# A change to a kernel

A Trainium2 kernel in raw Bass. Each change is traced through the code before it is run; then its result is given, and at the end why.

## The inputs

From the reference program:

~~~python
D_MODEL = 1024
BATCH = 1
SEQ = 512
DEPTH = 1
DEC_BATCH = 8
DEC_SEQ = 4
PAST_LEN = 4096
PAGE_SIZE = 128
S5_WIDTH = D_MODEL // 2
S5_GROUP = 16
S5_GROUPS = S5_WIDTH // S5_GROUP
S5_STATE = 64
MLA_HEADS = 8
QK_NOPE = 64
QK_ROPE = 32
V_DIM = 64
Q_LORA = 384
KV_LORA = 256
ROPE_BASE = 10000.0
Q_BLOCK = 128
D_FF = 2816
NORM_EPS = 1e-6
IN_WIDTH = S5_WIDTH + Q_LORA + KV_LORA + QK_ROPE + 2 * D_MODEL
SPLITS = (S5_WIDTH, S5_WIDTH + Q_LORA, S5_WIDTH + Q_LORA + KV_LORA,
          S5_WIDTH + Q_LORA + KV_LORA + QK_ROPE, S5_WIDTH + Q_LORA + KV_LORA + QK_ROPE + D_MODEL)
kernel_name = "hybrid_s5_mla_macaron_step"
~~~

The reference program's inputs, by name, type and shape:

~~~text
x_prompt: float32 [1, 512, 1024]
x_sample: float32 [8, 4, 1024]
cache_latent: float32 [1, 320, 128, 256]
cache_k_rope: float32 [1, 320, 128, 32]
state_ssm_re: float32 [1, 8, 32, 64]
state_ssm_im: float32 [1, 8, 32, 64]
page_table: int32 [8, 32]
g_ffn1: float32 [1, 1024]
w_ffn1_gate: float32 [1, 1024, 2816]
w_ffn1_up: float32 [1, 1024, 2816]
w_ffn1_down: float32 [1, 2816, 1024]
g_mix: float32 [1, 1024]
w_in: float32 [1, 1024, 3232]
s5_a_re: float32 [1, 32, 64]
s5_a_im: float32 [1, 32, 64]
s5_log_dt: float32 [1, 32]
s5_b_re: float32 [1, 32, 64, 16]
s5_b_im: float32 [1, 32, 64, 16]
s5_c_re: float32 [1, 32, 16, 64]
s5_c_im: float32 [1, 32, 16, 64]
s5_d: float32 [1, 32, 16]
w_glu: float32 [1, 512, 512]
b_glu: float32 [1, 512]
w_a_out: float32 [1, 512, 1024]
g_q: float32 [1, 384]
w_uq: float32 [1, 384, 8, 96]
g_kv: float32 [1, 256]
w_uk: float32 [1, 256, 8, 64]
w_uv: float32 [1, 256, 8, 64]
w_b_out: float32 [1, 512, 1024]
w_out: float32 [1, 1024, 1024]
g_ffn2: float32 [1, 1024]
w_ffn2_gate: float32 [1, 1024, 2816]
w_ffn2_up: float32 [1, 1024, 2816]
w_ffn2_down: float32 [1, 2816, 1024]
g_final: float32 [1024]
~~~

## The kernel

This version passes the check below. Parts that the changes do not touch are left out, as marked.

~~~python
import math
import numpy as np
import concourse.bass as bass
from concourse import mybir
FP = mybir.dt.float32
FR = mybir.dt.float32r
U32 = mybir.dt.uint32
I32 = mybir.dt.int32
ALU = mybir.AluOpType
ACT = mybir.ActivationFunctionType
AX = mybir.AxisListType
P = 128
# ... lines 13 to 16 left out
KC = D_MODEL // P
D_FF = 2816
BLOCKS = (6, 6, 6, 4)
NB = len(BLOCKS)
HEAD = 2
NLAST = BLOCKS[-1]
# ... lines 23 to 49 left out
def build(nc, a):
# ... lines 51 to 100 left out
    RX, RT, RH = 2 * KC * T4, 8 * T4, 2 * max(BLOCKS) * T4
# ... lines 102 to 110 left out
    hid_hi = inside("hid_hi", [max(BLOCKS), TOK], FR, rh, 0, RH)
    hid_lo = inside("hid_lo", [max(BLOCKS), TOK], FR, rh, max(BLOCKS) * T4, RH)
# ... lines 113 to 173 left out
    cq_hi = inside("cq_hi", [QC, TOK], FR, rs, 16384, RS)
    qparts = inside("qparts", [2, 2, TOK], FP, rs, 16384 + QC * T4, RS)
    w_ukt = inside("w_ukt", [H, KV_LORA], FP, rs, 8192, RS)
    q = at("q", [H, TOK], FP, h_at)
    kraw = at("kraw", [TOK], FP, h_at)
    ktrig = at("ktrig", [TOK], FP, h_at + T4)
    rkv = rms
    rq = inside("rq", [TOK], FP, rt, 4 * T4, RT)
    trigq = inside("trigq", [TOK], FP, rt, 5 * T4, RT)
    s_fwd = at("s_fwd", [4, 4, SEG], FP, h_at + RT - 8192)
    s_rot = inside("s_rot", [2, 4, SEG], FP, rt, 6 * T4, RT)
    n_last = inside("n_last", [2, ST, DEC_BATCH], FP, rh, 11 * T4, RH)
    s_bwd = inside("s_bwd", [4, 4, SEG], FP, rh, 11 * T4 + 1024, RH + RW)
    hprev = inside("hprev", [2, 2, 4, NC], FP, rh, 11 * T4 + 9216, RH + RW)
    newmask = inside("newmask", [DEC_BATCH * NEW], FP, rh, 0, RH)
    n_h0 = inside("n_h0", [2, ST, DEC_BATCH], FP, rh, 1024, RH)
    n_tmp = inside("n_tmp", [4, ST, DEC_BATCH], FP, rs, 32768, RS)
    qlat = inside("qlat", [LC, DEC_BATCH, HT], FP, rs, 0, RS)
    o_n = inside("o_n", [DEC_BATCH, KV_LORA], FP, rs, 8192, RS)
    kv = inside("kv", [RING, 512], FP, rs, 16384, RS + RH)
    v_new = at("v_new", [KV_LORA], FP, trig_at)
    qrep = at("qrep", [DEC_BATCH, HT], FP, trig_at + 1024)
    s_new = inside("s_new", [DEC_BATCH * NEW], FP, rw, 4096, RW)
    pt_new = inside("pt_new", [DEC_BATCH * HT], FP, rw, 5120, RW)
    kr = [at("kr%d" % i, [UJ, PAGE], FP, raw_at + 8192 + 1024 * i) for i in range(4)]
    NKR = len(kr)
    p_n = at("p_n", [2, UJ * PAGE], FP, raw_at + 12288)
    pt_n = at("pt_n", [2, UJ * P], FP, raw_at + 14336)
    NKV = 3
    def kv_place(v, page):
        f = v * UNIT % RING
        if f + UNIT <= RING:
            return f + page
        return page if page < GRP else f + page - GRP
    v_p = inside("v_p", [4, H * VD], FP, rt, 0, RT)
    k_h = [inside("k_h0", [SEQ], FP, rt, 8192, RT), inside("k_h1", [SEQ], FP, rt, 10240, RT), inside("k_h2", [SEQ], FP, rw, 14720, RW)]
    w_uk = inside("w_uk", [LC, H * NOPE], FP, rt, 12288, RT)
    diag = inside("diag", [2, P], FP, rt, 16384, RT)
    w_uv = inside("w_uv", [LC, H * VD], FP, rw, 0, RW)
    p_p = inside("p_p", [2, SEQ], FP, rw, 0, RW)
    pt_p = inside("pt_p", [2, SEQ], FP, rw, 4096, RW)
    o_t = inside("o_t", [UC, TOK], FP, rh, 8 * T4, RH)
    NG = 3
    gate_m = inside("gate_m", [NG, TOK], FP, rw, 8192, RW)
    NA = NG + 2
    gate_a = inside("gate_a", [2, TOK], FP, rs, 2048, RS)
    gate_b = [inside("gate_b%d" % x, [KC // 2, TOK], FP, start, offset, size)
              for x, (start, offset, size) in enumerate(((rh, 8192, RH), (rx, 8 * T4, RX)))]
    z_hi = inside("z_hi", [UC, TOK], FR, rx, 0, RX)
    z_lo = inside("z_lo", [UC, TOK], FR, rx, 4 * T4, RX)
    g_hi = inside("g_hi", [UC, TOK], FR, rx, 8 * T4, RX)
    g_lo = inside("g_lo", [UC, TOK], FR, rx, 12 * T4, RX)
    a_part = inside("a_part", [KC, TOK], FP, rx, 0, RX)
    w_uv2 = inside("w_uv2", [LC, H * VD], FP, rh, 2048, RH)
    m_hi = inside("m_hi", [KC, TOK], FR, rs, 0, RS)
    o_hi = inside("o_hi", [UC, TOK], FR, rs, 8 * T4, RS)
    o_lo = inside("o_lo", [UC, TOK], FR, rs, 12 * T4, RS)
    m_lo = inside("m_lo", [KC, TOK], FR, rs, 16 * T4, RS)
    olat = inside("olat", [LC, H, NEW], FP, rs, 24 * T4, RS)
    comb = inside("comb", [256], FP, rs, 24 * T4 + 2048, RS)
    sel = inside("sel", [DEC_BATCH, HT], FP, rh, 2048 + 4096, RH)
    b_part = inside("b_part", [2, TOK], FP, rt, 4 * T4, RT)
    merged = inside("merged", [2, TOK], FP, rt, 6 * T4, RT)
    h_kept = nc.dram_tensor("h_kept", [P, KC, TOK], FP, kind="Internal").ap()
    gates = nc.dram_tensor("gates", [2 * KC, P, TOK], FP, kind="Internal").ap()
    e = nc.alloc_psum_tensor("e", [P, 4, 512], FP)
    d = nc.alloc_psum_tensor("d", [P, 2, 2, 512], FP)
    GU = [2 * n for n in BLOCKS]
    MIX = ("u0", "u1", "c0", "c1", "c2", "g0", "u2", "u3", "g1", "r", "v0", "g2", "v1", "g3")
    NGP = 4
    S_MIX = 2 * D_FF // P + NB * KC
    S_Q = S_MIX + len(MIX)
    S_G = S_Q + H // 2
    S_GLU = S_G + 2 * KC - NGP
    S_A = S_GLU + UC // 2
    S_B = S_A + KC // 2
    S_OUT = S_B + KC // 2
    S_FFN2 = S_OUT + KC
    T_Q = S_MIX + len(MIX)
    T_B = T_Q + H
# ... lines 254 to 265 stand in the diff
    ORDER = []
    for n in range(NU):
        ORDER += [("P1", n), ("P7", n)] + [("P3", n - 1)] * (n > 0) + [("P6", n), ("P2", n)] + [("P4", n - 1)] * (n > 0) + [("P5", n)]
    ORDER += [("P3", NU - 1), ("P4", NU - 1)]
    NP = len(ORDER)
    T_LAST = T_FFN2 + 2 * HEAD + NP
    AT = {x: k for k, x in enumerate(ORDER)}
    KIND = {"P1": 0, "P2": 1, "P3": 2, "P5": 3, "P6": 4, "P7": 5, "P4": 6}
    X_ORDER = (0, 5, 4, 3, 1, 2, 6)
    def tile_of(j):
        b = next(b for b in range(NB) if j < sum(BLOCKS[:b + 1]))
        j0, nb = sum(BLOCKS[:b]), BLOCKS[b]
        return j if b + 1 == NB else j0 + (j - j0) // 2 + nb // 2 * ((j - j0) % 2)
    HELD = {"A11": (0, 5), "X": (1, 6), "A12": (2, 7), "A22": (3, 9, 10), "Y": (4, 8)}
    FROM = {"P1": "A11", "P2": "A12", "P7": "X", "P6": "A11", "P3": "A12", "P4": "A22", "P5": "Y"}
    READ = {"A11": (0, 0), "A12": (0, 1), "A22": (1, 1), "X": (0, 0), "Y": (1, 0)}
    ADDED = {"X": (1, 0), "Y": (1, 1)}
    LAST_READ = {"A11": "P6", "A12": "P3", "X": "P7", "A22": "P4", "Y": "P5"}
    LAST_HELD = (("X", NU), ("A11", NU), ("A22", NU), ("Y", NU), ("X", NU + 1), ("A12", NU), ("A11", NU + 1), ("A22", NU + 1))
    def weight_block(n, row, half):
        kind, where = UNITS2[n]
        if kind == "g":
            return a["w_gu2"][2 * tile_of(where) + row][:, half * KC // 2 * P:(half + 1) * KC // 2 * P]
        b, i = where
        w = BLOCKS[0] // 2 * P
        src, c = (a["w_d2a"], half * w) if b == 0 else (a["w_d2b"], (2 * (b - 1) + half) * w)
        return src[2 * i + row][:, c:c + w]
    def held(n, x):
        return HELD[x][n % len(HELD[x])]
    def wide(n, x):
        return wr[held(n, x)][:, 0:steps(n), :]
    def landed(n, x):
        name, first = WR_IN[held(n, x)]
        return sem[name], first + 16 * (n // len(HELD[x]) + 1)
    def added(n, x):
        return sem["acc_%s%d" % (x.lower(), n % 2)], 16 * (n // 2 + 1)
    def dense(n):
        return UNITS2[n][0] == "d"
    def pair_of(n):
        return UNITS2[n][1]
    def steps(n):
        return BLOCKS[0] // 2 if dense(n) else KC // 2
    def read_last(n, x):
        sums = {"A11": [(S.s4_sum, n + 1)], "X": [(S.s2_sum, n + 1)]}
        return [after("w_lod", AT[LAST_READ[x], n] + 1)] + sums.get(x, [])
    def before(n, x):
        return n - len(HELD[x])
    def before_unit(n, kind):
        return sum(1 for m in range(n) if UNITS2[m][0] == kind)
    def bank(n, x):
        i = 3 * (n % 2) + x
        return e[:, i, 0:HALF] if i < 3 else d[:, (i - 3) // 2, (i - 3) % 2, 0:HALF]
    def hidden_steps(q):
        if q == 0:
            return AT["P7", 2], AT["P3", 1], AT["P2", 2], AT["P4", 1]
        n = UNIT_OF["g", 2 * q + 1]
# ... lines 322 to 337 stand in the diff
    assert len(SUMS_AT) == len(HI_AT) == len(LO_A_AT) == len(LO_B_AT) == NQ and len(set(BLOCKS[:-1])) == 1
    MULTIPLIED_AT = {}
    for j in range(sum(BLOCKS) - 1):
        MULTIPLIED_AT.setdefault(multiplied_at(j), []).append(j)
    L_FREE = AT["P4", UNIT_OF["d", (NB - 2, KC // 2 - 1)]]
    L_THIRD = AT["P5", NU - 1]
    W_IN = {"r": 0, "v0": 1, "v1": 2, "c0": 3, "c1": 4, "c2": 5, "u0": 6, "u1": 7, "u2": 8, "u3": 9}
    J_GLU = 2 * (2 * KC - NGP)
    J_A = J_GLU + 2 * UC
    JOBS = J_A + 2 * KC
    Y_BANK = (2, 2, 2, 0)
    def jobs(n):
        if n < 22:
            return [2 + n]
        if n < 23:
            return []
        if n < 27:
            return [J_GLU + 2 * (n - 23), J_GLU + 2 * (n - 23) + 1]
        if n < 28:
            return []
        if n < 4 * H:
            return [J_A + 2 * (n - 28), J_A + 2 * (n - 28) + 1]
        return list(range(J_POST, JOBS))
    J_POST = J_A + 8
    def new_bank(r, k):
        return d[:, 0, k, :] if r else e[:, k, :]
    def job_bank(k):
        return d[:, 0, 0, 0:HALF] if k >= J_POST and (k - J_POST) % 2 == 0 else e[:, 3, 0:HALF]
    def branch_place(r):
        return gate_a[:, r % NA, :] if r % NA < 2 else gate_m[:, r % NA - 2, :]
    def job_slot(k):
        if k < J_GLU:
            return S_G + k // 2
        return S_GLU + (k - J_GLU) // 4 if k < J_A else S_A + (k - J_A) // 4
    def ends_slot(k):
        return k + 1 == JOBS or job_slot(k + 1) != job_slot(k)
    def raw_pos(s):
        return s % 2 if S_G <= s < S_OUT else s % NRAW
    def raw_count(s):
        p = raw_pos(s)
        first = sum(1 for x in range(p, S_G, NRAW))
        two = sum(1 for x in range(S_G + p, S_OUT, 2)) if p < 2 else 0
        if s < S_G:
            return s // NRAW + 1
        if s < S_OUT:
            return first + (s - S_G) // 2 + 1
        return first + two + (s - S_OUT) // NRAW + 1
    def raw_before(s):
        if S_G + 2 <= s < S_OUT + 2:
            return s - 2
        if s == S_G or s == S_G + 1:
            return s - 2
        if s == S_OUT + 2 or s == S_OUT + 3:
            return S_G - 6 + (s - S_OUT)
        return s - NRAW
    def last_tile(s):
        if s < S_Q:
            return s
        if s < S_G:
            return T_Q + 2 * (s - S_Q) + 1
        if s < S_OUT:
            return T_B + 2 * (s - S_B) + 1
        return T_OUT + s - S_OUT
    def slot_chunks(s):
        if s < S_MIX:
            r = s
            for nb in BLOCKS:
                if r < 2 * nb:
                    return 8
                r -= 2 * nb
                if r < KC:
                    return nb
                r -= KC
        return 6 if S_Q <= s < S_G else 8
    N_FFN1, N_MIX, N_Q, N_KV, N_FFN2, N_FIN = range(6)
    SQ0 = [0, 8, 16, 19, 21, 29]
    SUM0 = [0, 7, 14, 16, 17, 24]
    def column(v):
        return (UPB + 1) * (v // UPB) + v % UPB + 1
    def halves(ap):
# ... lines 418 to 442 left out
    LATER = {"slu": ("silu_done", sum(BLOCKS)), "mul": ("hid_done", sum(BLOCKS)), "h7h": ("hidh_done", sum(BLOCKS)), "h7l": ("hidl_done", sum(BLOCKS)),
             "w_hid": ("glu_act", UC), "w_lod": ("zg_done", UC), "pr": ("tile_done", T_FFN2 + 2 * HEAD),
# ... lines 445 to 453 left out
    S = type("Sems", (), sem)
# ... lines 455 to 457 left out
    def _(sp):
        def load(dst, src, s):
            sp.dma_start(dst, src).then_inc(s, 16)
        def slot(s, src, n, free=True):
            if free:
# ... lines 463 to 480 left out
        slot(1, a["w_gu1"][1], 8, free=False)
        load(ones[:, :], a["ones"], S.ones_in)
        load(lane[:, :], a["lane"], S.ones_in)
        slot(2, a["w_gu1"][2], 8, free=False)
        slot(3, a["w_gu1"][3], 8, free=False)
# ... lines 486 to 493 left out
        def ffn_slots():
            s, g, c = 0, 0, 0
            for b, nb in enumerate(BLOCKS):
# ... lines 497 to 499 left out
                down, o = (a["w_d1a"], 0) if b == 0 else (a["w_d1b"], c - BLOCKS[0])
# ... lines 501 to 633 left out
        for i in range(2 * HEAD):
# ... lines 635 to 640 left out
        for t, n, x in sorted((7 * n + when[x], n, x) for n in range(2, NU) for x in HELD):
            weight_load(n, x)
        for m in range(KC):
# ... lines 644 to 647 left out
            sp.dma_start(wr[i][:, 0:NLAST, :], a["w_d2b"][m, :, (BLOCKS[1] + BLOCKS[2]) * P:].rearrange("p (c n) -> p c n", n=P)
# ... lines 649 to 655 left out
    def _(act):
# ... lines 657 to 706 left out
        def ffn(norm, g_next, norm_next):
            s, t, f = 0, 0, 0
            for b, nb in enumerate(BLOCKS):
# ... lines 710 to 741 left out
        def part_hi(k):
# ... lines 743 to 752 left out
            if typ == "P6":
                act.wait_ge(S.s2_sum, n + 1)
            elif typ == "P3":
# ... lines 756 to 773 left out
        def hidden_hi(q):
            act.wait_ge(*after("hvt", q + 1))
            c = q % (BLOCKS[0] // 2)
            nc.scalar.copy(h7_hi[c][:, 0:3, :], hv[:, 0:3, :]).then_inc(S.h7h, 1)
            nc.scalar.copy(h7_hi[c][:, 3:7, :], hv[:, 3:7, :]).then_inc(S.h7h, 1)
        def last_hidden_hi(i):
            if i == NLAST - 1:
                act.wait_ge(*after("mul", sum(BLOCKS)))
            else:
                act.wait_ge(*after("mul", sum(BLOCKS) - NLAST + i + 1))
# ... lines 784 to 788 left out
        def ffn2():
            s, t = S_FFN2, T_FFN2
            def product_out(k):
                typ, n = ORDER[k]
                act.wait_ge(*after("pr", k + 1))
                if not dense(n):
                    j = pair_of(n)
                    if typ == "P1":
# ... lines 797 to 801 left out
                    if typ == "P6":
                        nc.scalar.copy(upb[j % NSL][:, 0:HALF], bank(n, 0)).then_inc(S.p6_out, 1)
                    if typ == "P3":
# ... lines 805 to 825 left out
            for k, (typ, n) in enumerate(ORDER):
# ... lines 827 to 831 left out
                if typ == "P5" and not dense(n):
# ... lines 833 to 1048 left out
    def _(pool):
# ... lines 1050 to 1073 left out
        def ffn():
            t, f = 0, 0
            for b, nb in enumerate(BLOCKS):
# ... lines 1077 to 1103 left out
        def ffn2():
            for n, x in ((0, "Y"), (1, "X"), (1, "Y")):
                add_block(n, x)
            for n in range(-1, NU):
                if 2 <= n + 2 < NU:
                    add_block(n + 2, "X")
                if 2 <= n + 2 < NU:
# ... lines 1111 to 1212 left out
    def _(dve):
# ... lines 1214 to 1264 left out
        def ffn(norm, g_next, x_count):
            s, t, f = 0, 0, 0
            for b, nb in enumerate(BLOCKS):
# ... lines 1268 to 1310 left out
        def part_lo(k):
# ... lines 1312 to 1314 left out
            if k >= NP + 6:
                dve.wait_ge(*after("mul", sum(BLOCKS) - 1))
# ... lines 1317 to 1323 left out
            if typ == "P7":
                dve.wait_ge(*landed(n, "A22"))
                dve.wait_ge(*after("w_lod", AT["P1", n] + 1))
# ... lines 1327 to 1344 left out
        def multiplied(j):
            dve.wait_ge(*after("slu", j + 1))
            if j >= HEAD:
# ... lines 1348 to 1366 left out
        def hidden_lo(q, i):
            c = q % (BLOCKS[0] // 2)
# ... lines 1369 to 1381 left out
        def product_out(typ, n):
            if dense(n):
                if typ == "P1":
# ... lines 1385 to 1389 left out
                if typ == "P6":
                    add_half(n, 1, 0, bank(n, 0), -0.5, S.p6_out)
                if typ == "P5":
                    add_half(n, 1, 1, bank(n, 0), -0.5, S.c22, (S.p7_out, n + 1))
                if typ == "P3":
# ... lines 1395 to 1403 left out
            if typ == "P5":
# ... lines 1405 to 1411 left out
        def ffn2():
# ... lines 1413 to 1469 left out
            j = sum(BLOCKS) - 1
            dve.wait_ge(*after("c12", NU))
            dve.wait_ge(*after("c21", NU))
# ... lines 1473 to 1917 left out
    def _(pe):
# ... lines 1919 to 1930 left out
        def tile(s, t, pos, c0, nk, xh, xl, i_s=0, i_t=0, free=True, **kw):
            pe.wait_ge(S.lo_done, s + 1 + i_s)
            if free:
                pe.wait_ge(S.evac, t - 1 + i_t)
            products(t % 2, pos, c0, nk, xh, xl, **kw).then_inc(S.tile_done, 1)
        def column_sums(norm, bank, before=None):
# ... lines 1937 to 1961 left out
        def last_down(t):
            nb = NLAST
            def first(m):
                if m in (2, 3):
                    pe.wait_ge(*after("c12", NU - 1))
                if m == 4:
                    pe.wait_ge(*after("c21", NU - 1))
                if m == 5:
                    pe.wait_ge(*after("c11", NU))
                if m == 6:
                    pe.wait_ge(*after("c12", NU))
                if m == 7:
                    pe.wait_ge(*after("c21", NU))
# ... lines 1975 to 1995 left out
        def product(k):
            typ, n = ORDER[k]
            pe.wait_ge(*after("w_lod", k + 1))
            if n >= 2:
                older = n - 2
                if typ == "P1":
# ... lines 2002 to 2006 left out
            if typ == "P6":
                pe.wait_ge(*after("p1_out", n + 1))
            if typ == "P5":
                pe.wait_ge(S.p6_out, n + 1)
            if typ in ("P3", "P4"):
# ... lines 2012 to 2015 left out
            if dense(n):
                pe.wait_ge(*after("h7l", 2 * (BLOCKS[0] // 2) * (pair_of(n)[0] + 1)))
# ... lines 2018 to 2020 left out
            for c in range(steps(n)):
                xh, xl = (h7_hi[c][:, x, :], h7_lo[c][:, x, :]) if dense(n) else (x7_hi[:, x, c, :], x7_lo[:, x, c, :])
                for w, v in ((ws_hi, xh), (ws_hi, xl), (ws_lo, xh)):
                    ins = mm(out, w[k % NWS][:, c, :], v, start=typ in ("P1", "P2", "P7") and c == 0 and w is ws_hi and v is xh,
                             stop=c == steps(n) - 1 and w is ws_lo, skip_group_check=typ in ("P6", "P5", "P3", "P4"))
            ins.then_inc(S.pr, 1)
        def ffn2(norm, x_count, before):
# ... lines 2028 to 2030 left out
            for r in range(1, 2 * HEAD):
                tile(s + r, t + r, r % 2, 0, KC, x_hi, x_lo)
            pe.wait_ge(S.rms_done, norm + 1)
            for k in range(NP - 2):
                if ORDER[k] == ("P1", 1):
                    pe.wait_ge(S.evac, t + 2 * HEAD)
                product(k)
            last_down(E_LAST)
        def ffn(norm, x_count, before):
            s, t, f = 0, 0, 0
            for b, nb in enumerate(BLOCKS):
# ... lines 2042 to 2386 left out
def laid_out(i):
# ... lines 2388 to 2393 left out
    for n in (1, 2):
        g, u_, dn = (one["w_ffn%d_%s" % (n, w)] for w in ("gate", "up", "down"))
        out["w_gu%d" % n] = np.stack([chunks(g), chunks(u_)], 1).reshape(-1, P, D_MODEL)
        cut = BLOCKS[0] * P
# ... lines 2398 to 2479 left out
~~~

## The check

Each version is built for the chip and then run in the instruction-level simulator with its race detector on. The run must end, and the outputs must be finite and agree with the reference within bounds. A version can fail by a data race, a semaphore race, a deadlock, NaN or inf, wrong values, a read of memory that it has not written, or a refusal by the build. The simulator fills memory that was never written with NaN and refuses most reads of bytes that still belong to an earlier tile. The race detector takes semaphore waits and drains, with what follows from them, as order. Queue order serves between TensorE's matmuls and transposes, except in the row-tile case below; on another engine it does not order a compute instruction's write after an earlier compute instruction's read, whatever the distance. It also counts as data races, when nothing orders them, two engines on one PSUM bank and 32-partition quadrant, reads included; two matmuls from different row tiles of one tiling mode into one bank and quadrant; and two Pool instructions in which different Q7 cores both read or both write the same 16 partitions, the cores being counted from each operand's start partition. A wait on an engine's compute instruction covers its earlier compute instructions. Most reads of SBUF or PSUM bytes last written under another tensor's name are refused, padding included.

## Change 1, to the kernel above

~~~diff
--- before.py
+++ after.py
@@ -254,12 +254,13 @@
     T_OUT = T_B + KC
     T_FFN2 = T_OUT + KC
     E_LAST = T_FFN2 + 2 * HEAD
+    AHEAD = 3
     UNITS2 = []
     for b, nb in enumerate(BLOCKS):
         j0 = sum(BLOCKS[:b])
-        UNITS2 += [("g", j) for j in range(j0, j0 + nb) if j >= HEAD and not (b and j < j0 + 2)]
+        UNITS2 += [("g", j) for j in range(j0, j0 + nb) if j >= HEAD and not (b and j < j0 + AHEAD)]
         if b + 1 < NB:
-            UNITS2 += [("g", j) for j in range(j0 + nb, j0 + nb + 2)]
+            UNITS2 += [("g", j) for j in range(j0 + nb, j0 + nb + AHEAD)]
             UNITS2 += [("d", (b, i)) for i in range(KC // 2)]
     NU = len(UNITS2)
     UNIT_OF = {j: n for n, j in enumerate(UNITS2)}
@@ -322,16 +323,14 @@
         b = next(b for b in range(NB) if q < sum(BLOCKS[:b + 1]) // 2)
         if b and q == sum(BLOCKS[:b]) // 2:
             free = AT["P4", UNIT_OF["d", (b - 1, KC // 2 - 1)]]
-            return free - 5, free, free + 1, free + 2
-        if q == sum(BLOCKS[:b + 1]) // 2 - 1:
-            return AT["P1", n + 2], AT["P1", n + 2], AT["P3", n + 1], AT["P6", n + 2]
+            return free - 4, free - 2, free + 1, free + 3
         return AT["P7", n + 2], AT["P3", n + 1], AT["P5", n + 2], AT["P3", n + 2]
     def multiplied_at(j):
         if j < HEAD:
             return (AT["P1", 0], AT["P5", 1])[j]
         n = UNIT_OF["g", 2 * (j // 2) + 1]
-        if n + 1 < NU and UNITS2[n + 1][0] == "d":
-            return AT["P5", n + KC // 2]
+        if n + 2 < NU and UNITS2[n + 2][0] == "d" and j % 6 < 2:
+            return AT["P5", n + 1 + KC // 2]
         return AT["P5", n + 1] if n + 1 < NU else AT["P5", NU - 1]
     NQ = (sum(BLOCKS) - NLAST) // 2
     SUMS_AT, HI_AT, LO_A_AT, LO_B_AT = ({hidden_steps(q)[i]: q for q in range(NQ)} for i in range(4))
~~~

### Trace

1. The diff by hunk.
 - Hunk 1: adds `AHEAD = 3` and replaces the literal 2 in `UNITS2`, so three gate/up units of the next block precede each run of dense units.
 - Hunk 2a: `hidden_steps` for a block's first pair goes from `free - 5, free, free + 1, free + 2` to `free - 4, free - 2, free + 1, free + 3`. This touches hv, `h7_hi`, `h7_lo` and semaphores hvt, h7h, h7l.
 - Hunk 2b: the branch for a block's last pair goes, so it takes the general steps.
 - Hunk 2c: `multiplied_at` delays a pair to `AT["P5", n + 1 + KC // 2]` when unit n+2 is dense and `j % 6 < 2`.

2. Units, with KC = 8.
 - Block 0: g2..g5 at 0–3, g6, g7, g8 at 4–6, dense at 7–10.
 - Block 1: g9, g10, g11 at 11–13, g12, g13, g14 at 14–16, dense at 17–20.
 - Block 2: g15, g16, g17 at 21–23, g18, g19, g20 at 24–26, dense at 27–30.
 - Block 3: g21 at 31.
 NU is 32, as before (old dense runs: 6–9, 16–19, 26–29). Every j from 2 to 21 appears once. NP stays 224, so the last two `LAST_HELD` indices and semaphore totals by unit keep their size.

3. Positions in `ORDER`. Unit 0 has 5 entries and later units 7. For 1 ≤ n ≤ 31, P1 is at 7n−2, P7 at 7n−1, P6 at 7n+1, P2 at 7n+2 and P5 at 7n+4. P3 of n is at 7n+7 and P4 at 7n+10, except unit 31's at 222 and 223.

4. Can the dictionaries collide and trip `assert len(SUMS_AT) == ... == NQ`? NQ = (22−4)/2 = 9. The new tuples are:
 - q0 (13,14,16,17), q1 (20,21,25,28), q2 (34,35,39,42);
 - q3 with free = 80: (76,78,81,83);
 - q4 (90,91,95,98), q5 (104,105,109,112);
 - q6 with free = 150: (146,148,151,153);
 - q7 (160,161,165,168), q8 (174,175,179,182).
 Each column holds nine distinct keys, and each q's sum follows the previous q's last low half, so the assert holds.

5. Is each pair multiplied before its sum? q1: unit of g3 is 1, P5 of 2 = 18, sum at 20. q2: P5 of 4 = 32, sum at 34. q3: n = 5, unit 7 is dense, 6 % 6 = 0, so P5 of 10 = 74, sum at 76. q4: n = 11, P5 of 12 = 88, sum at 90. q5: 102, then 104. q6: P5 of 20 = 144, then 146. q7: P5 of 22 = 158, then 160; q8: 172, then 174. Each sum comes later in the list.

6. Does the removed last-pair branch leave a dense block without its hidden data? q2's low halves are placed at 39 and 42. The first dense product is P1 of unit 7 at 47, and PE waits `h7l` for 2·3·1 = 6. q5 ends at 112 against P1 of 17 at 117, and q8 at 182 against P1 of 27 at 187. In nominal order the producers are ahead.

7. Does holding three pairs overrun `upb[j % NSL]`? NSL is not printed. In the old version j = 4 and 5 were multiplied at 32, while P6 of unit 4 (j = 6) was copied out at 29, so at least three slots were already required. With three slots, j = 8 (unit 6, from 40) reuses j = 5's slot, released at 32. j = 9 (unit 11, from 75) reuses j = 6's, released at 74. j = 11 (unit 13, from 89) reuses j = 8's, released at 88. j = 21 (unit 31, from 215) reuses j = 18's, released at 214. Three suffice.

8. The tail. `L_FREE` moves from P4 of 29 = 213 to P4 of 30 = 220; `L_THIRD` stays P5 of 31 = 221. j = 18 and 19 are multiplied at 214 (was 207), j = 20 at 221 as before. The lines that place `last_hidden_hi` inside the loop are left out, so whether an offset from 220 still fits below 224 cannot be told. It stays an open risk.

9. Now the moved high-half copy. Who reads `h7_hi` when q3 is written? PE does, for dense units: `xh, xl = (h7_hi[c][:, x, :], h7_lo[c][:, x, :])` for c in 0..2 and the slice x of the product's kind. Unit 10 is the last dense unit of block 0. Its P3 is at 77 and its P4 at 80 = free. P4 has kind 6.

10. What does ACT write? `hidden_hi(3)` has c = 3 % 3 = 0, so it writes `h7_hi[0][:, 0:3, :]` and then `h7_hi[0][:, 3:7, :]`. The second contains slice 6, the one P4 of unit 10 reads at 80. It also destroys data that P4 still needs if it runs early. Its only wait is `act.wait_ge(*after("hvt", q + 1))`.

11. Can hvt carry the order? It belongs to the sums placed at 76, before P4 at 80 in every list. The sums' inputs are the multiplied pair j = 6, 7, which needs none of block 0's dense products. On the printed lines, hvt at 4 says nothing about `pr` reaching 81.

12. Can ACT's own earlier waits carry it? `product_out(k)` has `act.wait_ge(*after("pr", k + 1))`. If called at its own index, iteration 80 has waited for 81, exactly what the old placement at free needed. At iteration 78 (P6 of unit 11) the same line gives 79 at most, covering products through 78. P3 of unit 10 at 77 is then done, P4 at 80 is not. Loop lines are left out, and a weight-part wait could run ahead. It could lead by only a few places before ACT's copies of P1 and P6 stalled PE, since P6 waits for p1_out and P5 for p6_out three places later. A lead of two or more would close the hole; no printed line shows one.

13. Would PE's queue help? No: P4 is on TensorE and the copy on ScalarE, and the Trainium skill says engines run in parallel and meet only through semaphores. The same pattern returns at q6: copy at 148, P4 of unit 20 at 150.

14. The low halves. They stay after free, at 81 and 83, and 151 and 153. Only the high half crossed P4, so nothing new arises here.

15. Weighing. The unit list, the assert, the slots and the order of multiplications close. The first likely fault is `h7_hi[0][:, 3:7, :]` written at 78 with no printed wait on the product at 80 that reads slice 6: a data race between ScalarE and TensorE. Second comes the tail's `L_FREE` at 220, which could give a hang but rests on unseen lines. The forecast is a data race, with doubt because part of the ACT loop is out of sight.

Verdict before the run: it fails with a data race (chance of passing: 42 in 100).

### Result

The version failed with a data race.

~~~text
RaceCondition: Single-core race (core 0)
WRITE(h7_hi0_87) without proper synchronization with prior op READ(h7_hi0_87) which is PE instruction #8092, but this WRITE is only synchronized with PE instructions through #8077.
Prior Instruction I-17179 :  PE Matmult out=[dt.float32@e_set+1024:[[2048, 128], [1, 272]]] in=[dt.float32r@h7_hi0_87_set+1632:[[1904, 128], [1, 272]], dt.float32r@ws_lo0_124_set:[[512, 128], [1, 128]]] start_tensor_calc=False stop_tensor_calc=False tile_size=(128, 128) tile_position=(0, 0) 
Current Instruction I-4709 : ACT TensorCopy out=[dt.float32r@h7_hi0_87_set+816:[[1904, 128], [1, 1088]]] in=[dt.float32@hv_103_set+816:[[2176, 128], [1, 1088]]]  update:S[hidh_done]++1
~~~

## Trying a fix

Step 12 found it. ACT's copy at element 816 is `h7_hi[0][:, 3:7, :]`; PE #8092 reads element 1632, slice 6, in P4 at 80. Coverage through #8077 is likely pr 79. The line with `free - 2` must return this copy to `free`, for q6 too.

~~~diff
--- before.py
+++ after.py
@@ -324,5 +324,5 @@
         if b and q == sum(BLOCKS[:b]) // 2:
             free = AT["P4", UNIT_OF["d", (b - 1, KC // 2 - 1)]]
-            return free - 4, free - 2, free + 1, free + 3
+            return free - 4, free, free + 1, free + 3
         return AT["P7", n + 2], AT["P3", n + 1], AT["P5", n + 2], AT["P3", n + 2]
     def multiplied_at(j):
~~~

At `free`, 80 and 150, the high copy stands at the P4 step where the passing kernel had it, so the wait for that product likely precedes it. HI_AT keeps nine distinct keys, and the low halves still follow. A wait inside `hidden_hi` at 78 could instead hold back p6_out and stall PE. The remaining risk is the tail, where `L_FREE` is now 220 and left-out lines may assume more room. A pass is somewhat more likely than not. Chance of passing: 64 in 100.

The patched version passed the check.

The pass confirms that the high copy at `free` (80 and 150) is ordered after P4 in the check, and that `L_FREE` at 220 does no harm there; it was not run on a chip. The patch cures the fault and gives up only the two-product earlier start of that copy. That a wait at 78 could "stall PE" was a guess at left-out loop lines, and no run tried it.

## Why change 1 failed

The deciding rule comes from the Trainium skill's overview, "Trainium Architecture — The Big Picture": the engines run in parallel and synchronize only through semaphores. hvt orders the copy after its own sums, not after the P4 at `free`, which still reads the old slice 6. Before the change, `free` as the second value likely put the copy behind `pr` = free + 1; the ACT loop lines are left out. A chip could be harmed too: an early copy gives P4 the next pair's data.

The trace in hindsight. The forecast was right, by the true cause. Steps 9, 10 and 12 decided it. Step 12's talk of a possible lead of two rested on left-out loop lines; the message settles that no such lead orders the pair. Step 8's tail doubt, `L_FREE` at 220, also rested on left-out lines; the patched version keeps that value and passed, so it is no failure in the check. The recurrence at q6 in step 13 was not run to a report of its own; the one patched line moves that copy too.

To carry over. When a schedule table moves a copy into a reused buffer, find the last product that reads each slice and check that some wait still orders the writer after it. Where that wait is an inherited one on `pr`, it must reach at least one past that product's index.
